# A change to a kernel

A Trainium2 kernel in raw Bass. Each change is traced through the code before it is run; then its result is given, and at the end why.

## The inputs

From the reference program:

~~~python
D_MODEL = 1024
BATCH = 1
SEQ = 256
DEPTH = 2
D_FF = 2816
GDN_HEADS = 8
GDN_DK = 128
GDN_DV = 128
CONV_K = 4
CHUNK = 64
MLA_HEADS = 8
Q_LORA = 384
KV_LORA = 256
QK_NOPE = 128
QK_ROPE = 64
V_HEAD = 128
ROPE_THETA = 10000.0
Q_BLOCK = 128
EPS = 1e-6
N_MOD = 9
GDN_QK = GDN_HEADS * GDN_DK
GDN_V = GDN_HEADS * GDN_DV
GDN_CONV_C = 2 * GDN_QK + GDN_V
MLA_QK = QK_NOPE + QK_ROPE
IN_SIZES = (GDN_CONV_C, GDN_V, GDN_HEADS, GDN_HEADS, Q_LORA, KV_LORA, QK_ROPE, D_MODEL, D_MODEL)
N_IN = GDN_CONV_C + GDN_V + 2 * GDN_HEADS + Q_LORA + KV_LORA + QK_ROPE + 2 * D_MODEL
MEM_LEN = 256
RMS_EPS = 1e-6
NEG_INF = -1e30
FOX_HEAD_DIM = 64
FOX_HEADS = (D_MODEL // 2) // FOX_HEAD_DIM
DIFF_QK_DIM = 64
DIFF_V_DIM = 2 * DIFF_QK_DIM
DIFF_HEADS = (D_MODEL // 2) // DIFF_V_DIM
ATTN_IN_WIDTH = 3 * FOX_HEADS * FOX_HEAD_DIM + FOX_HEADS + DIFF_HEADS * (4 * DIFF_QK_DIM + DIFF_V_DIM)
MLSTM_HEADS = 4
MLSTM_V_DIM = D_MODEL // MLSTM_HEADS
MLSTM_QK_DIM = MLSTM_V_DIM // 2
def setup_inputs(seed=0):
    out = dict(first_inputs(seed))
    for name, value in second_inputs(seed + 1).items():
        if name != "x":
            out[name + "_2"] = value
    return out
def setup_inputs(seed=0):
    import zlib
    import numpy as np
    out = dict(_drawn_inputs(seed))
    spreads = {}
    factors = {'mla_q_lat_gain': 7.07,
     'mla_kv_lat_gain': 3.098,
     'mla_q_norm': 7.186,
     'mla_k_norm': 7.267,
     'mix_norm_2': 4.035,
     'xattn_norm_2': 8.0,
     'mem_norm_2': 8.0,
     'ffn_norm_2': 4.45,
     'diff_lq2_2': 4.779,
     'diff_lk2_2': 8.0,
     'diff_subln_2': 7.915,
     'mlstm_b_i_2': 8.0,
     'mlstm_head_norm_2': 8.0,
     'ffn_conv_b_2': 4.237,
     'final_norm_2': 2.812}
    for name, (base, spread) in spreads.items():
        noise = np.random.default_rng([zlib.crc32(name.encode()), seed]).standard_normal(out[name].shape)
        drawn = base * np.exp(spread * noise) if base else spread * noise
        out[name] = __import__('jax').numpy.asarray(drawn.astype(out[name].dtype))
    for name, factor in factors.items():
        out[name] = (out[name] * factor).astype(out[name].dtype)
    return out
~~~

## The kernel

This version passes the check below. Parts that the changes do not touch are left out, as marked.

~~~python
from contextlib import ExitStack
import math
import numpy as np
import concourse.bass as bass
from concourse import mybir
F32 = mybir.dt.float32
I32 = mybir.dt.int32
ALU = mybir.AluOpType
ACT = mybir.ActivationFunctionType
AXX = mybir.AxisListType.X
P = 128
T = 256
D = 1024
KD = D // P
DEPTH = 2
DFF = 2816
NF = DFF // P
EPS = 1e-6
RING = 5
AHEAD = 3
TPS = 16
# ... lines 22 to 38 left out
SLABS_1 = 33 + 17 + 3 + 8 + 4 + 3 + 2 + 4 + 4 + 33
SLABS_2 = 2 * (9 + 4 + 4 + 16 + 33)
SLABS = DEPTH * SLABS_1 + SLABS_2
ADA = 72
HEAD = 2 * RING
# ... lines 44 to 53 stand in the diff
           q_lat_gain=3, kv_lat_gain=2, qn_nope=1, qn_rope=1, kn_nope=1, kn_rope=1)
_C2 = dict(mix=8, xattn=8, mem=8, ffn=8, cw=3 * 44, cb=44)
_CS = dict(c=8, fox_bf=1, subln=1, mconv=32, b_i=1, b_f=1, head=8, final=8,
           lq1=64, lk1=64, lq2=64, lk2=64)
_CK = dict(ones=128, ident=128, cmask=512, bmask=512, upper=128, levels=7 * 128, rot=128, half=256,
# ... lines 59 to 68 left out
def columns(table):
    at, out = 0, {}
# ... lines 71 to 80 left out
class Count:
    def __init__(self):
        self.seen = {n: 0 for n in EVENTS}
    def value(self, name, more=0):
        return self.seen[name] + more
    def next(self, name, n=1):
        self.seen[name] += n
        return self.seen[name]
def build(nc, wstream, astream, crow, xT, memT, pos, par1, par2, pars, const, outT):
    ctx = ExitStack()
    with ctx:
        def sb(name, shape, dt=F32):
            return ctx.enter_context(nc.sbuf_tensor(name, shape, dt))
        def sem(name):
            return ctx.enter_context(nc.semaphore(name))
        ring = sb("ring", [P, RING, TPS * P])
        x = sb("x", [P, KD, T])
        h = sb("h", [P, KD, T])
        sq = sb("sq", [P, KD, T])
# ... lines 100 to 104 left out
        mulc = sb("mulc", [P, 48])
# ... lines 106 to 116 left out
        arena = sb("arena", [P, 26200])
        psum = ctx.enter_context(nc.psum_tensor("psum", [P, 8, 512], F32))
# ... lines 119 to 128 left out
        def L2(layer, name, j=0):
            a = C2[name][0] + j
            return p2[:, layer, a:a + 1]
        def S(name, j=0):
            a = CS[name][0] + j
            return psm[:, a:a + 1]
        def area(at, *shape):
            n = int(np.prod(shape))
            v = arena[:, at:at + n]
            if len(shape) == 1:
                return v
            names = "abcd"[:len(shape)]
            kw = {m: s for m, s in zip(names, shape)}
# ... lines 142 to 147 stand in the diff
        lat = area(12288, 6, T)
        ba = area(13824, 2, T)
        TMP = 14336
        posi = area(TMP + 2 * T, T).bitcast(I32)
# ... lines 152 to 157 left out
        DT = area(TMP + 6144, 8, P)
        vtok = area(TMP + 7168, 8, P)
        vn = area(TMP + 8192, 8, P)
        RB = area(TMP + 9216, 4, P)
# ... lines 162 to 178 left out
        LB = area(TMP + 6144, 2, 2, 2, T)
# ... lines 180 to 196 left out
        MX, NM, SM, RC = 64, 72, 80, 88
        FC, EM = 96, 112
        LAM = 128
        RT = 132
        def bank(b, n=1, w=512):
            return psum[:, b:b + n, 0:w]
        slab_used = sem("slab_used")
        bank_free = sem("bank_free")
        products_for_dve = sem("products_for_dve")
        products_for_act = sem("products_for_act")
        operands_of_dve = sem("operands_of_dve")
        inputs_for_act = sem("inputs_for_act")
        operands_of_act = sem("operands_of_act")
        functions_for_dve = sem("functions_for_dve")
        sems = dict(operands_of_act=operands_of_act, functions_for_dve=functions_for_dve, operands_of_dve=operands_of_dve, inputs_for_act=inputs_for_act)
        landed = [sem(f"slab_landed{s}") for s in range(RING)]
        ada_landed = [sem(f"ada_landed{s}") for s in range(AHEAD)]
        ada_used = sem("ada_used")
        head_landed = [sem(f"head_landed{b}") for b in range(HEAD)]
        cond_in = sem("cond_in")
        norm_inputs_in = sem("norm_inputs_in")
        squares_summed = sem("squares_summed")
        norm_summed = sem("norm_summed")
        memory_moved = sem("memory_moved")
        conv_done = sem("conv_done")
        silu_done = sem("silu_done")
# ... lines 223 to 228 stand in the diff
        y_out = sem("y_out")
        fills_ready = sem("fills_ready")
        arena_free = sem("arena_free")
        result_ready = sem("result_ready")
        def col(at, b, n=1):
            return small[:, at + b:at + b + n]
# ... lines 235 to 265 left out
        def value_bank(kind, j):
            if kind == "fox":
                return 6 + j // 2 % 2
            if kind == "diff":
                return 6 if j < DH - 1 else 0
# ... lines 271 to 276 stand in the diff
            for b in range(HEAD):
                if b == 1:
                    sp.dma_start(condb[:], crow.broadcast_to((P, D))).then_inc(cond_in, 16)
                    sp.dma_start(x[:], xT).then_inc(norm_inputs_in, 16)
                    sp.dma_start(kst[:], const).then_inc(norm_inputs_in, 16)
                sp.dma_start(ring[:, b // 2, b % 2 * D:(b % 2 + 1) * D], astream[b]).then_inc(head_landed[b], 16)
# ... lines 283 to 288 left out
            for i in range(SLABS):
# ... lines 290 to 295 left out
                if i >= RING:
                    sp.wait_ge(slab_used, i - RING + 1)
                sp.dma_start(ring[:, i % RING], wstream[i]).then_inc(landed[i % RING], 16)
# ... lines 299 to 306 left out
        def _(pool):
# ... lines 308 to 310 left out
            pool.drain().then_inc(fills_ready, 1)
# ... lines 312 to 314 left out
        def _(pe):
            cnt = Count()
            at = [0]
            def slab_wait(i):
                pe.wait_ge(landed[i % RING], 16 * (i // RING + 1))
            def tile_at(slot, t, n=P):
                return ring[:, slot, t * P:t * P + n]
            def fresh():
                pe.wait_ge(bank_free, cnt.value("bank_free"))
            def linear(nt, kt, rhs, event=None, tps=TPS, burst=False, after={}):
                fresh()
                left = nt * kt
                t = 0
                job = 0
                for n in range(nt):
                    if n % 2 == 0:
                        if job >= 3 and not burst:
                            pe.wait_ge(bank_free, cnt.value("bank_free", job - 2))
                        job += 1
                    out = psum[:, (job - 1) % 4, (n % 2) * T:(n % 2 + 1) * T]
                    for k in range(kt):
                        if event and n == 0:
                            pe.wait_ge(sems[event], cnt.next(event))
                        if t == 0:
                            slab_wait(at[0])
                        mm = pe.matmul(out, lhsT=tile_at(at[0] % RING, t), rhs=rhs(k), start=k == 0,
                                       stop=k == kt - 1)
                        t += 1
                        left -= 1
                        if t == tps or left == 0:
                            mm.then_inc(slab_used, 1)
                            at[0] += 1
                            t = 0
                    if n in after:
                        after[n]()
                cnt.seen["bank_free"] += job
            def pairs(rhs, event, after=None):
                cnt.seen[event] += KD
                for s in range(NF):
                    slot = at[0] % RING
                    slab_wait(at[0])
                    if s >= 3:
                        pe.wait_ge(bank_free, cnt.value("bank_free", s - 2))
                    elif s == 0:
                        fresh()
                    for n in range(2):
                        for k in range(KD):
                            if s == 0 and n == 0:
                                pe.wait_ge(sems[event], cnt.value(event, k + 1 - KD))
# ... lines 364 to 366 left out
                    mm.then_inc(slab_used, 1)
# ... lines 368 to 371 left out
            def tokens_out(nslab, lhs):
                fresh()
                for j in range(nslab):
                    slab_wait(at[0])
                    if j >= 3:
                        pe.wait_ge(bank_free, cnt.value("bank_free", j - 2))
                    for t in range(2):
                        for k in range(KD):
                            mm = pe.matmul(psum[:, j % 4, t * T:(t + 1) * T],
                                           lhsT=lhs(k)[:, t * P:(t + 1) * P],
                                           rhs=ring[:, at[0] % RING, k * T:(k + 1) * T], start=k == 0,
                                           stop=k == KD - 1)
# ... lines 384 to 389 stand in the diff
                    mm = pe.matmul(psum[:, 7, 0:T], lhsT=ones, rhs=sq[:, k], start=k == 0, stop=k == kt - 1)
                mm.then_inc(norm_summed, 1)
            def norm():
                pe.wait_ge(squares_summed, cnt.next("squares_summed"))
                pe.matmul(psum[:, 7, 0:T], lhsT=ones, rhs=sq[:, 0], start=True, stop=False)
# ... lines 395 to 398 left out
            def norm_memory():
                pe.wait_ge(squares_summed, cnt.next("squares_summed"))
                pe.matmul(psum[:, 7, 0:T], lhsT=ones, rhs=sqm[:, 0], start=True, stop=True).then_inc(norm_summed, 1)
            def token_roots():
# ... lines 403 to 405 left out
                mm.then_inc(products_for_dve, 1)
            def memory_filler():
                first, base = at[0], 8 * (at[0] > DEPTH * SLABS_1 + SLABS_2 // 2)
                done = [0]
                at[0] += 8
                def fill(kind, tiles):
                    for f in range(done[0], done[0] + tiles):
                        job, a, k = f // TPS, f // KD % 2, f % KD
                        slot = (first + job) % RING
                        if f % TPS == 0:
                            slab_wait(first + job)
                            if f == 0:
                                pe.wait_ge(operands_of_act, cnt.next("operands_of_act"))
                            if job >= 1 and (kind == "diff" or job >= 2):
                                pe.wait_ge(memory_moved, base + (job if kind == "diff" else job - 1))
# ... lines 421 to 424 left out
                        if f % TPS == TPS - 1:
                            mm.then_inc(slab_used, 1)
                    done[0] += tiles
                    if kind == "fox" and done[0] == sum(FILL_FOX):
                        pe.wait_ge(memory_moved, base + done[0] // TPS)
# ... lines 430 to 435 left out
            def attention(kind, fill=None, tiles=()):
                units = heads_plan(kind)
                n = len(units)
                for i in range(n + 2):
# ... lines 440 to 459 left out
                    if 0 <= i - 2 < n:
# ... lines 461 to 463 left out
                        for d in range(len(u["v"][0])):
                            bk = value_bank(kind, j)
# ... lines 466 to 481 left out
            def mixer_filler(layer):
                done = [0]
                base = 16 * layer
# ... lines 485 to 500 left out
            def branch_filler(layer):
                first = at[0]
# ... lines 503 to 577 left out
            def delta_rule(layer, fill):
# ... lines 579 to 584 left out
                for g in range(2):
# ... lines 586 to 630 left out
                    mm.then_inc(products_for_dve, 1)
            def mla(layer, fill):
# ... lines 633 to 641 left out
                slab_wait(at[0])
# ... lines 643 to 648 left out
                mm.then_inc(slab_used, 1)
# ... lines 650 to 667 left out
                mm.then_inc(products_for_dve, 1)
                pe.wait_ge(operands_of_dve, cnt.next("operands_of_dve"))
                attention("mla", branch_filler(layer), FILL_BRANCH)
            def cross(layer):
                linear(8, KD, lambda k: h2[:, k], event="operands_of_dve", after={1: norm})
                fresh()
# ... lines 674 to 681 stand in the diff
                if layer == 0:
                    norm_all(KD)
# ... lines 684 to 690 stand in the diff
                       after={11: latent_norms, 13: decay_columns, 19: lambda: head_sums(4)})
                fill = mixer_filler(layer)
                at[0] += 11
                delta_rule(layer, fill)
                mla(layer, fill)
                linear(8, KD, lambda k: qn[:, k])
# ... lines 697 to 703 stand in the diff
            tokens_out(4, lambda k: h[:, k])
            fresh()
            pe.wait_ge(operands_of_dve, cnt.next("operands_of_dve"))
            for t in range(2):
                pe.transpose(psum[:, 5, t * P:(t + 1) * P], fr[:, 0, t * P:(t + 1) * P], ident)
            rows(fr[:, 0], FH, T).then_inc(products_for_dve, 1)
# ... lines 710 to 725 left out
            rows(fr[:, 0], LH, T).then_inc(products_for_dve, 1)
# ... lines 727 to 740 left out
        def _(act):
            cnt = Count()
            E = nc.scalar.activation
            def log_and_exp():
                nc.scalar.preload_act_table_set("natural_log_exp_and_others")
            def norm(kt, shift=None, dst=None, squared=False, std=std[:]):
                log_and_exp()
                if squared:
                    for k in range(0, kt, 2):
                        act.wait_ge(inputs_for_act, cnt.next("inputs_for_act"))
# ... lines 751 to 760 left out
            def memory_gain(layer):
                a = C2["mem"][0]
                for k in range(KD):
                    last = E(memg[:, k], memx[:, k], ACT.Identity, scale=p2[:, layer, a + k:a + k + 1])
                last.then_inc(operands_of_act, 1)
            def memory_evacuator(layer):
                first = DEPTH * SLABS_1 + layer * (SLABS_2 // 2) + 9 + 4
# ... lines 768 to 799 left out
            def mixer(layer):
                base = layer * SLABS_1
# ... lines 802 to 894 left out
            def attention(kind, evacuate=None, tiles=()):
                units = heads_plan(kind)
                n = len(units)
                for i in range(n + 2):
                    if i < n:
                        b = i % 2
                        act.wait_ge(inputs_for_act, cnt.next("inputs_for_act"))
                        for m in range(len(units[i]["maps"])):
                            for t in range(2):
# ... lines 904 to 906 left out
                                last = E(LB[:, b, m, t], src, ACT.Exp, bias=col(NM, b * 4 + m * 2 + t),
# ... lines 908 to 910 left out
                        if kind == "mlstm":
                            last = E(col(EM, b * 2, 2), col(EM, b * 2, 2), ACT.Exp)
# ... lines 913 to 988 left out
        def _(dve):
            cnt = Count()
            V = nc.vector
            D = dve.drain
            TS, TT, STT = V.tensor_scalar, V.tensor_tensor, V.scalar_tensor_tensor
# ... lines 994 to 1021 left out
                           op1=ALU.mult).then_inc(sems["inputs_for_act" if shifted else "operands_of_dve"], 1)
            def both(v, n=2):
                return v.unsqueeze(1).broadcast_to((v.shape[0], n, T))
            def square_memory():
                dve.wait_ge(mem_in, 16)
                TT(sqm, memx, memx, ALU.mult)
                for n in (4, 2, 1):
                    D()
                    last = TT(sqm[:, 0:n], sqm[:, 0:n], sqm[:, n:2 * n], ALU.add)
                last.then_inc(squares_summed, 1)
            def scale_memory():
                root_of_mean(KD * P, stdm, msm)
                TT(memx, memx, both(stdm, KD), ALU.mult).then_inc(inputs_for_act, 1)
            def token_roots():
                D().then_inc(operands_of_dve, 1)
                dve.wait_ge(products_for_dve, cnt.next("products_for_dve"))
                V.tensor_copy(col(RT, 0, 2), psum[:, 5, 0:P + 1:P])
                D()
            def jobs(nt, kt, tps=TPS, per=2):
                for j in range((nt + per - 1) // per):
                    n = min(per, nt - per * j)
                    last = (per * j + n) * kt - 1
                    dve.wait_ge(slab_used, cnt.value("slab_used", last // tps + 1))
                    yield per * j, n, psum[:, j % 4, 0:n * T].rearrange("p (a t) -> p a t", a=n)
                cnt.seen["slab_used"] += (nt * kt + tps - 1) // tps
            def copy_out(nt, kt, dst, tps=TPS):
                for n0, n, b in jobs(nt, kt, tps):
                    V.tensor_copy(dst(n0, n), b).then_inc(bank_free, 1)
            def residual(nt_kt, gcol, turn=None, scaled_to=None, gain=None):
                D()
                for n0, n, b in jobs(KD, nt_kt):
                    if gcol is None:
                        last = TT(x[:, n0:n0 + n], x[:, n0:n0 + n], b, ALU.add)
                    else:
                        for a in range(n):
                            last = STT(out=x[:, n0 + a], in0=b[:, a], scalar=mulc[:, gcol + n0 + a:gcol + n0 + a + 1],
                                       in1=x[:, n0 + a], op0=ALU.mult, op1=ALU.add)
                    last.then_inc(bank_free, 1)
                    D().then_inc(inputs_for_act, 1)
                    if scaled_to is not None:
                        for k in (n0, n0 + 1):
                            TS(scaled_to[:, k], x[:, k], gain(k), None, ALU.mult).then_inc(operands_of_dve, 1)
                    if turn is not None and n0 < KD - 2:
                        ada_sums(turn + (n0 + 2) * nt_kt // TPS)
                    if n0 < KD - 2:
                        dve.wait_ge(functions_for_dve, cnt.next("functions_for_dve"))
                        if n0 > 0:
                            TT(sq[:, 0:2], sq[:, 0:2], sq[:, n0:n0 + 2], ALU.add)
                        if n0 == KD - 4:
# ... lines 1071 to 1076 stand in the diff
                    if b < HEAD:
                        dve.wait_ge(head_landed[b], 16)
                        w = ring[:, b // 2, b % 2 * KD * P:(b % 2 + 1) * KD * P]
                    else:
                        dve.wait_ge(ada_landed[b % AHEAD], 16 * ((b - HEAD) // AHEAD + 1))
                        w = aring[:, b % AHEAD]
                    STT(out=w, in0=w, scalar=1.0, in1=condb[:], op0=ALU.mult, op1=ALU.mult,
                        accum_out=sums[:, b:b + 1]).then_inc(ada_used, 1)
                    blocks[0] += 1
            def swiglu(turn):
                for s in range(NF):
                    dve.wait_ge(functions_for_dve, cnt.next("functions_for_dve"))
# ... lines 1089 to 1094 stand in the diff
                lo, hi = 24 * n, 24 * n + 16
                TT(mods[:, lo:hi], sums[:, layer * ADA + lo:layer * ADA + hi], p1[:, layer, a + lo:a + hi], ALU.add)
                D()
                a = C1[("norm_ffn1", "norm_mix", "norm_ffn2")[n]][0]
                STT(out=mulc[:, 8 * n:8 * n + 8], in0=mods[:, lo + 8:lo + 16], scalar=1.0,
                    in1=p1[:, layer, a:a + 8], op0=ALU.add, op1=ALU.mult)
# ... lines 1101 to 1109 left out
            def conv_taps(dst, src, taps):
                nt = len(taps)
                first = 4 - nt
                for a in range(2):
                    TS(dst[a], src[:, a, first:first + T], taps[0](a), None, ALU.mult)
                for j in range(1, nt):
                    D()
                    for a in range(2):
                        last = STT(out=dst[a], in0=src[:, a, first + j:first + j + T], scalar=taps[j](a),
                                   in1=dst[a], op0=ALU.mult, op1=ALU.add)
                return last
            def conv_layer(n, tap, dst, turn=None, root=None):
                for n0, _, b in jobs(2 * n, KD):
                    if root is None:
                        V.tensor_copy(cbuf[:, :, 3:3 + T], b).then_inc(bank_free, 1)
                    else:
                        TT(cbuf[:, :, 3:3 + T], b, both(root), ALU.mult).then_inc(bank_free, 1)
                    D()
                    conv_taps([dst[:, n0], dst[:, n0 + 1]], cbuf,
                                               [lambda a, j=j: tap(j, n0 + a) for j in range(4)]).then_inc(inputs_for_act, 1)
# ... lines 1130 to 1132 left out
            def attention(kind, scale, evacuate=None, tiles=()):
                units = heads_plan(kind)
                n = len(units)
                def stage(i):
                    b = i % 2
                    nm = len(units[i]["maps"])
                    dve.wait_ge(products_for_dve, cnt.next("products_for_dve"))
# ... lines 1140 to 1170 left out
                def normalise(i):
# ... lines 1172 to 1196 left out
                    for t in range(2):
                        r = col(RC, b * 4 + t)
                        if kind == "diff":
                            last = STT(out=LB[:, b, 0, t], in0=LB[:, b, 0, t], scalar=r, in1=LB[:, b, 1, t],
                                       op0=ALU.mult, op1=ALU.subtract)
                        else:
                            last = TS(LB[:, b, 0, t], LB[:, b, 0, t], r, None, ALU.mult)
                    last.then_inc(operands_of_dve, 1)
                for i in range(n + 2):
# ... lines 1206 to 1209 left out
                    if 0 <= i - 2 < n and units[i - 2]["out"]:
                        dve.wait_ge(products_for_dve, cnt.next("products_for_dve"))
                        j = i - 2
                        bk = value_bank(kind, j)
                        for d, dst in enumerate(units[j]["out"]):
                            last = V.tensor_copy(dst, psum[:, bk, d * T:(d + 1) * T])
# ... lines 1216 to 1220 left out
            def branch_evacuator(layer):
                first, done = layer * SLABS_1 + 66, [0]
# ... lines 1223 to 1250 left out
            def mixer_inputs(layer):
                base = layer * SLABS_1
# ... lines 1253 to 1299 left out
            def delta_rule(layer):
# ... lines 1301 to 1308 left out
                def product():
                    dve.wait_ge(products_for_dve, cnt.next("products_for_dve"))
                convolve(layer, 8)
                for g in range(2):
# ... lines 1313 to 1315 left out
                    for u in range(8):
                        j, c = u // 2, u % 2
                        last = TS(DT[:, u], rows4[:, j, c * P:(c + 1) * P],
# ... lines 1319 to 1341 left out
                    for s in range(1, 7):
# ... lines 1343 to 1351 left out
                        for a in range(2):
                            product()
                            v = TTI[:, 4 * a:4 * a + 4]
                            last = TT(v, v, one(4 + a), ALU.subtract)
# ... lines 1356 to 1363 left out
                    for j in range(4):
                        last = TS(RB[:, j], psum[:, 0, j * P:(j + 1) * P], DT[:, 2 * j, P - 1:P], None, ALU.mult)
# ... lines 1366 to 1375 left out
                    for j in range(4):
                        bc = BC + 8 + 4 * g + j
                        last = TS(RB[:, j], RB[:, j], small[:, bc:bc + 1], None, ALU.mult)
# ... lines 1379 to 1389 left out
            def mla(layer):
                base = layer * SLABS_1
# ... lines 1392 to 1424 left out
                D().then_inc(inputs_for_act, 1)
# ... lines 1426 to 1429 left out
                dve.wait_ge(products_for_dve, cnt.next("products_for_dve"))
# ... lines 1431 to 1447 left out
            def cross(layer):
                root_of_mean(KD * P)
                for n0, n, b in jobs(8, KD):
                    TT(xq[:, n0:n0 + n], b, both(std[:]), ALU.mult).then_inc(bank_free, 1)
                attention("mem", XSCALE)
                residual(KD, None, scaled_to=h2, gain=lambda k: L2(layer, "ffn", k))
            def conv_ffn(layer):
                root_of_mean(KD * P)
                for s in range(NF):
                    dve.wait_ge(slab_used, cnt.next("slab_used"))
                    TT(cbuf[:, :, 3:3 + T], psum[:, s % 4].rearrange("p (a t) -> p a t", a=2), both(std[:]),
                       ALU.mult).then_inc(bank_free, 1)
# ... lines 1460 to 1463 left out
                    conv_taps([gate4[:, 0], gate4[:, 1]], cbuf,
                              [lambda a, j=j: par("cw", 44 * j + 22 * a) for j in range(3)]).then_inc(inputs_for_act, 1)
                    D()
# ... lines 1467 to 1473 stand in the diff
                D()
                TS(ang, ang, kst[:, CK["freq"][0]:CK["freq"][1]], None, ALU.mult)
                D()
# ... lines 1477 to 1497 left out
                D().then_inc(inputs_for_act, 1)
            dve.wait_ge(functions_for_dve, cnt.next("functions_for_dve"))
# ... lines 1500 to 1502 left out
            TT(sq[:], x[:], x[:], ALU.mult).then_inc(operands_of_dve, 1)
            ada_sums(0)
            dve.wait_ge(inputs_in, 64)
            for layer in range(DEPTH):
                base = layer * SLABS_1
                now[0] = layer
                modulation(layer, 0)
                norm(x, KD, lambda k: mulc[:, k:k + 1], h, squared=True)
                if layer == 0:
                    angles()
                    dve.wait_ge(functions_for_dve, cnt.next("functions_for_dve"))
                swiglu(base)
# ... lines 1515 to 1521 stand in the diff
                gains(layer, 2)
                mixer_inputs(layer)
                delta_rule(layer)
                mla(layer)
                for n0, n, b in jobs(8, KD):
                    v = gates[:, 8 + n0:8 + n0 + n]
                    TT(v, v, b, ALU.mult)
                    D()
# ... lines 1530 to 1542 stand in the diff
            D()
            root_of_mean(KD * P)
            for n0, n, b in jobs(17, KD):
                if n0 < 8:
                    TT(qa[:, n0:n0 + n], b, both(std[:]), ALU.mult).then_inc(bank_free, 1)
                elif n0 < 16:
                    for a in range(2):
                        k2 = 2 * (n0 - 8 + a)
                        TT(kz[0:64, k2], b[0:64, a], std[0:64], ALU.mult)
                        last = TT(kz[64:128, k2 + 1], b[64:128, a], std[64:128], ALU.mult)
                    last.then_inc(bank_free, 1)
                else:
                    TT(fr[:, 0], b[:, 0], std[:], ALU.mult).then_inc(bank_free, 1)
# ... lines 1556 to 1561 left out
            D().then_inc(inputs_for_act, 1)
            token_roots()
            for n0, n, b in jobs(8, KD):
                for t in range(2):
                    r = col(RT, t)
                    if n0 < 4:
                        for e in range(2):
                            last = TS(va[:, t, 2 * n0 + e:2 * n0 + 4:2, 64 * e:64 * e + 64],
                                      b[:, t].rearrange("p (i e d) -> p i e d", i=2, e=2)[:, :, e], r, None, ALU.mult)
                    else:
                        last = TS(vd[:, t, n0 - 4:n0 - 2], b[:, t].rearrange("p (i d) -> p i d", i=2), r, None,
                                  ALU.mult)
                last.then_inc(bank_free, 1)
            dve.wait_ge(functions_for_dve, cnt.next("functions_for_dve"))
# ... lines 1576 to 1581 left out
            V.tensor_copy(fr[:, 0], fr[:, 1]).then_inc(operands_of_dve, 1)
            dve.wait_ge(products_for_dve, cnt.next("products_for_dve"))
# ... lines 1584 to 1594 left out
            D().then_inc(inputs_for_act, 1)
            dve.wait_ge(functions_for_dve, cnt.next("functions_for_dve"))
# ... lines 1597 to 1603 left out
            TT(sq[:, 0:4], d4, d4, ALU.mult).then_inc(operands_of_dve, 1)
# ... lines 1605 to 1607 left out
            TS(d4, d4, 1.0 - LAMBDA_INIT, None, ALU.mult)
            D()
            for _ in range(KD):
                D().then_inc(operands_of_dve, 1)
            cnt.seen["slab_used"] += 8
# ... lines 1613 to 1619 stand in the diff
                if n0 < 16:
                    TT(og[:, n0 - 8:n0 - 6], b, both(std[:]), ALU.mult).then_inc(bank_free, 1)
                else:
                    TT(fr, b, both(std[:]), ALU.mult).then_inc(bank_free, 1)
                    D()
                    TS(fr[:, 0], fr[:, 0], S("b_i"), None, ALU.add)
                    TS(fr[:, 1], fr[:, 1], S("b_f"), None, ALU.add)
            D()
            D().then_inc(inputs_for_act, 1)
            D().then_inc(inputs_for_act, 1)
            token_roots()
            for n0, n, b in jobs(8, KD):
                for t in range(2):
                    last = TS(xv[:, t, n0 * P:n0 * P + T], b[:, t], col(RT, t), None, ALU.mult)
                last.then_inc(bank_free, 1)
            dve.wait_ge(functions_for_dve, cnt.next("functions_for_dve", 4 + 2))
# ... lines 1636 to 1642 left out
            TT(fr[:, 0], fr[:, 0], fr[:, 1], ALU.subtract).then_inc(operands_of_dve, 1)
            dve.wait_ge(products_for_dve, cnt.next("products_for_dve"))
# ... lines 1645 to 1650 left out
            TT(sq[:], h[:], h[:], ALU.mult).then_inc(operands_of_dve, 1)
            inverse_root(sq[:, 0:4], ms8[:, 0:4], rs8[:, 0:4])
            for k in range(KD):
                scaled(h[:, k], h[:, k], S("head", k), sq[:, k // 2])
            D()
            for k in range(KD):
                TT(h[:, k], h[:, k], og[:, k], ALU.mult).then_inc(operands_of_dve, 1)
            cnt.seen["slab_used"] += 8
# ... lines 1659 to 1665 stand in the diff
            D().then_inc(result_ready, 1)
def weight_tiles(w):
    w = np.asarray(w)
    k, n = w.shape
    full = -(-n // P) * P
    if full != n:
        w = np.concatenate([w, np.zeros((k, full - n), w.dtype)], 1)
    return w.reshape(k // P, P, full // P, P).transpose(2, 0, 1, 3)
def slabs_of(*parts, tps=TPS):
    tiles = np.concatenate([p.reshape(-1, P, P) for p in parts])
    n = -(-len(tiles) // tps)
    full = np.zeros((n, TPS, P, P), tiles.dtype)
    for s in range(n):
        part = tiles[s * tps:(s + 1) * tps]
        full[s, :len(part)] = part
# ... lines 1681 to 1686 stand in the diff
    return w.reshape(k // P, P, n // per, per).transpose(2, 1, 0, 3).reshape(n // per, P, k // P * per)
def cols(v):
    v = np.asarray(v).reshape(-1)
    return v.reshape(-1, P).T
def head_col(v):
    v = np.asarray(v).reshape(-1)
    return np.concatenate([v, np.zeros(P - len(v), v.dtype)])[:, None]
def lay_out(i):
    w, ada = [], []
    par1, par2 = [], []
# ... lines 1697 to 1703 stand in the diff
        q, k, v = (weight_tiles(qkv[:, n:n + 1024]) for n in (0, 1024, 2048))
        w.append(slabs_of(*[weight_tiles(t) for t in (b, a, ql, kl, np.concatenate([kp, kp], 1))], k, q))
        fills = slabs_of(v, *[weight_tiles(t) for t in (z, ga, gb)])
        qu = np.asarray(i["mla_w_q_up"][l]).reshape(384, MH, 192)
        w.append(fills[:11])
        w.append(slabs_of(weight_tiles(qu[:, :, :P].reshape(384, -1)), weight_tiles(qu[:, :, P:].reshape(384, -1)),
                          tps=12))
        ku = np.asarray(i["mla_w_kv_up"][l]).reshape(256, MH, 256)
        w.append(slabs_of(weight_tiles(ku[:, :, :P].reshape(256, -1))))
        w.append(fills[11:12])
        w.append(token_slabs(ku[:, :, P:].reshape(256, -1), per=1024))
        w.append(fills[12:])
        w.append(slabs_of(weight_tiles(i["w_branch_a"][l])))
# ... lines 1717 to 1723 stand in the diff
            cols(i["gdn_conv"][l]), head_col(i["gdn_a_log"][l]), head_col(i["gdn_dt_bias"][l]),
            cols(i["gdn_out_gain"][l]), cols(i["mla_q_lat_gain"][l]), cols(i["mla_kv_lat_gain"][l]),
            cols(qn[:P]), cols(np.concatenate([qn[P:], qn[P:]])),
            cols(kn[:P]), cols(np.concatenate([kn[P:], kn[P:]]))], 1))
    for l in range(DEPTH):
        if l == 0:
            win = np.asarray(i["attn_w_in_2"][0])
            at = np.cumsum([0, 512, 512, 512, 8, 512, 512, 512])
# ... lines 1732 to 1735 left out
        else:
            win = np.asarray(i["mlstm_w_in_2"][0])
            at = np.cumsum([0, 1024, 1024, 4, 4, 1024])
# ... lines 1739 to 1743 left out
        w.append(slabs_of(weight_tiles(wkv[:, :D])))
        w.append(token_slabs(wkv[:, D:]))
        w.append(slabs_of(weight_tiles(out)))
        w.append(slabs_of(weight_tiles(i["xattn_wq_2"][l])))
# ... lines 1748 to 1754 stand in the diff
    assert stream.shape == (SLABS, P, TPS * P), stream.shape
    def spread(v):
        return np.broadcast_to(np.asarray(v).reshape(1, -1), (P, np.asarray(v).size))
# ... lines 1758 to 1764 left out
    return dict(wstream=stream, astream=np.concatenate(ada), crow=np.asarray(i["c"]).reshape(1, D), xT=act_layout(i["x"]), memT=act_layout(i["mem_2"]),
                pos=np.asarray(i["positions"]).reshape(1, T).astype(np.int32), par1=np.stack(par1),
                par2=np.stack(par2), pars=pars, const=constants())
# ... lines 1768 to 1801 left out
~~~

## The check

Each version is built for the chip and then run in the instruction-level simulator with its race detector on. The run must end, and the outputs must be finite and agree with the reference within bounds. A version can fail by a data race, a semaphore race, a deadlock, NaN or inf, wrong values, a read of memory that it has not written, or a refusal by the build. The simulator fills memory that was never written with NaN and refuses most reads of bytes that still belong to an earlier tile.

## Change 1, to the kernel above

~~~diff
--- before.py
+++ after.py
@@ -44,10 +44,12 @@
 HEAD_ALL = 16
 def ada_turns():
     turn = {b: 0 for b in range(16)}
-    turn |= {16 + n: 1 + n * 21 // 36 for n in range(36)}
-    turn |= {52 + n: 23 + n // 2 for n in range(20)}
+    turn |= {16 + n: 1 + n // 2 for n in range(44)}
+    turn |= {60 + n: 23 + n * 10 // 12 for n in range(12)}
     turn |= {72 + n: 33 + n // 2 for n in range(12)}
-    turn |= {84 + n: SLABS_1 - 33 + n // 2 for n in range(60)}
+    turn |= {84 + n: SLABS_1 - 36 + n // 2 for n in range(6)}
+    turn |= {90 + n: SLABS_1 - 33 + n // 2 for n in range(44)}
+    turn |= {134 + n: SLABS_1 - 11 + n for n in range(10)}
     return turn
 TURN = ada_turns()
 _C1 = dict(ada_b=72, norm_ffn1=8, norm_mix=8, norm_ffn2=8, conv=96, a_neg=1, dt=1, out_gain=1,
@@ -142,6 +144,9 @@
             return v.rearrange(f"p ({' '.join(names)}) -> p {' '.join(names)}", **kw)
         hidden = area(0, NF, T)
         gate4 = area(6144, 4, T)
+        down_sums = area(7168, 2, 4, 4, P)
+        quads = area(7168 + 4096, 8, P)
+        down_tokens = area(14336, NF // 2, 4, P)
         qkv = area(0, 24, T)
         zg = area(6144, 8, T)
         gates = area(8192, 16, T)
@@ -223,6 +228,7 @@
         fill_moved = sem("fill_moved")
         branch_moved = sem("branch_moved")
         roots_read = sem("roots_read")
+        weights_summed = sem("weights_summed")
         freed = {}
         inputs_in = sem("inputs_in")
         mem_in = sem("mem_in")
@@ -271,6 +277,9 @@
             return 6 + j % 2
         def memory_bank(kind, job):
             return 7 if kind == "diff" else 1 + 2 * (job % 2)
+        first_down = [layer * SLABS_1 + n for layer in range(DEPTH) for n in (22, SLABS_1 - 11)]
+        first_down += [DEPTH * SLABS_1 + (layer + 1) * (SLABS_2 // 2) - 11 for layer in range(DEPTH)]
+        quarter_sums = dict(M1=(0, 0), M2=(0, 1), M6=(0, 2), M5=(2, 0), M7=(2, 1), M3=(1, 0), M4=(3, 0))
         block = ctx.enter_context(nc.Block())
         @block.sync
         def _(sp):
@@ -384,6 +393,52 @@
                     mm.then_inc(slab_used, 1)
                     at[0] += 1
                 cnt.seen["bank_free"] += nslab
+            def down():
+                first = at[0]
+                rounds = first_down.index(first)
+                units = [(p, m) for p in range(KD // 2) for m in range(NF // 2)]
+                for j in range(11):
+                    slot = at[0] % RING
+                    new = down_sums[:, j % 2]
+                    slab_wait(at[0])
+                    if j == 0:
+                        pe.wait_ge(weights_summed, 33 * rounds + 1)
+                    if j == 2:
+                        fresh()
+                    mine = units[4 * j:4 * j + 4]
+                    for p in sorted({p for p, m in mine}):
+                        b = 4 - 4 * (p % 2)
+                        if p >= 2 and mine[0][0] < p or p >= 2 and mine[0][1] == 0:
+                            pe.wait_ge(bank_free, cnt.value("bank_free", p - 1))
+                        for name, (bk, c) in quarter_sums.items():
+                            need = dict(M6=2, M5=2, M7=2, M3=3).get(name, 0)
+                            if need and p == mine[0][0]:
+                                pe.wait_ge(weights_summed, 33 * rounds + 3 * j + need)
+                            out = psum[:, b + bk, c * P:(c + 1) * P]
+                            for u, (q, m) in enumerate(mine):
+                                if q != p:
+                                    continue
+                                x1, x2 = hidden[:, 2 * m], hidden[:, 2 * m + 1]
+                                t = down_tokens[:, m]
+                                w, v = dict(M1=(tile_at(slot, u), x1[:, 0:P]),
+                                            M2=(tile_at(slot, 4 + u), x2[:, 0:P]),
+                                            M3=(new[:, 3, u], x2[:, P:T]),
+                                            M4=(tile_at(slot, 12 + u), t[:, 3]),
+                                            M5=(new[:, 0, u], t[:, 0]),
+                                            M6=(new[:, 2, u], t[:, 1]),
+                                            M7=(new[:, 1, u], t[:, 2]))[name]
+                                mm = pe.matmul(out, lhsT=w, rhs=v, start=m == 0, stop=m == NF // 2 - 1,
+                                               skip_group_check=True)
+                                if m == NF // 2 - 1 and name in ("M6", "M7", "M3", "M4"):
+                                    mm.then_inc(products_for_dve, 1)
+                                    mm = None
+                    if mm is None:
+                        assert j == 10
+                        pe.drain().then_inc(slab_used, 1)
+                    else:
+                        mm.then_inc(slab_used, 1)
+                    at[0] += 1
+                cnt.seen["bank_free"] += KD // 2
             def norm_all(kt, sq=sq):
                 pe.wait_ge(operands_of_dve, cnt.next("operands_of_dve"))
                 for k in range(kt):
@@ -674,8 +729,7 @@
                 attention("mem")
                 linear(8, KD, lambda k: h[:, k])
                 pairs(lambda k: h2[:, k], "operands_of_dve", after=norm)
-                pe.wait_ge(operands_of_dve, cnt.next("operands_of_dve"))
-                linear(8, NF, lambda k: hidden[:, k])
+                down()
             pe.wait_ge(norm_inputs_in, 32)
             pe.wait_ge(fills_ready, 1)
             for layer in range(DEPTH):
@@ -684,7 +738,7 @@
                 else:
                     norm()
                 pairs(lambda k: h[:, k], "operands_of_act")
-                linear(8, NF, lambda k: hidden[:, k])
+                down()
                 norm()
                 freed[layer] = cnt.value("bank_free")
                 linear(24, KD, lambda k: h[:, k], event="operands_of_act",
@@ -697,7 +751,7 @@
                 linear(8, KD, lambda k: gates[:, 8 + k])
                 norm()
                 pairs(lambda k: h[:, k], "operands_of_act")
-                linear(8, NF, lambda k: hidden[:, k])
+                down()
             assert at[0] == DEPTH * SLABS_1, at[0]
             linear(17, KD, lambda k: h[:, k], event="operands_of_dve", after={1: norm, 9: norm_memory})
             token_roots()
@@ -1071,6 +1125,87 @@
                             D()
                             TT(sq[:, 0], sq[:, 0], sq[:, 1], ALU.add).then_inc(squares_summed, 1)
                 D()
+            def token_sums(m, n):
+                v = hidden[:, 2 * m:2 * m + 2 * n].rearrange("p (m j) (l t) -> p m j l t", j=2, l=2)
+                t = down_tokens[:, m:m + n]
+                TT(t[:, :, 0], v[:, :, 0, 1], v[:, :, 0, 0], ALU.subtract)
+                TT(t[:, :, 2], v[:, :, 1, 1], v[:, :, 0, 1], ALU.subtract)
+                D()
+                TT(t[:, :, 1], v[:, :, 1, 1], t[:, :, 0], ALU.subtract)
+                D()
+                TT(t[:, :, 3], t[:, :, 1], v[:, :, 1, 0], ALU.subtract)
+            def weight_sums(first, j):
+                i = first + j
+                w = ring[:, i % RING].rearrange("p (a t) -> p a t", a=4)
+                new = down_sums[:, j % 2].rearrange("p a u t -> p a (u t)")
+                dve.wait_ge(landed[i % RING], 16 * (i // RING + 1))
+                if j >= 2:
+                    dve.wait_ge(slab_used, i - 1)
+                TT(new[:, 0], w[:, 2], w[:, 3], ALU.add)
+                TT(new[:, 1], w[:, 0], w[:, 2], ALU.subtract).then_inc(weights_summed, 1)
+                D()
+                TT(new[:, 2], new[:, 0], w[:, 0], ALU.subtract).then_inc(weights_summed, 1)
+                D()
+                TT(new[:, 3], w[:, 1], new[:, 2], ALU.subtract).then_inc(weights_summed, 1)
+            def before_down(s, first):
+                if s % 4 == 3:
+                    D()
+                    token_sums(s // 2 - 1, 2)
+                if s in (18, 20):
+                    D()
+                    weight_sums(first, s // 2 - 9)
+                if s == NF - 1:
+                    D()
+                    token_sums(s // 2, 1)
+            def down(gcol, turn=None, scaled_to=None, gain=None):
+                def product():
+                    dve.wait_ge(products_for_dve, cnt.next("products_for_dve"))
+                def add_to_x(n, v, last=False):
+                    if gcol is None:
+                        return TT(x[:, n], x[:, n], v, ALU.add)
+                    return STT(out=x[:, n], in0=v, scalar=mulc[:, gcol + n:gcol + n + 1], in1=x[:, n], op0=ALU.mult,
+                               op1=ALU.add)
+                first = cnt.value("slab_used")
+                for j in range(11):
+                    if j + 2 < 11:
+                        weight_sums(first, j + 2)
+                    if j in (2, 5, 8, 10):
+                        n0 = 2 * ((j - 1) // 3) if j < 10 else KD - 2
+                        b = 4 - 4 * (n0 // 2 % 2)
+                        product()
+                        D()
+                        V.tensor_copy(quads[:, 7], psum[:, b, 0:P])
+                        D()
+                        TT(quads[:, 0:5:4], quads[:, 7:8].broadcast_to((P, 2, P)),
+                           psum[:, b, P:3 * P].rearrange("p (a t) -> p a t", a=2), ALU.add)
+                        D()
+                        product()
+                        TT(quads[:, 5:7], quads[:, 4:5].broadcast_to((P, 2, P)),
+                           psum[:, b + 2, 0:2 * P].rearrange("p (a t) -> p a t", a=2), ALU.add)
+                        D()
+                        product()
+                        TT(quads[:, 1:4:2], quads[:, 5:7], psum[:, b + 1:b + 3, 0:P], ALU.add)
+                        D()
+                        add_to_x(n0, quads[:, 0:2].rearrange("p a t -> p (a t)"))
+                        product()
+                        TT(quads[:, 2], quads[:, 6], psum[:, b + 3, 0:P], ALU.subtract).then_inc(bank_free, 1)
+                        D()
+                        add_to_x(n0 + 1, quads[:, 2:4].rearrange("p a t -> p (a t)"))
+                        D().then_inc(inputs_for_act, 1)
+                        if scaled_to is not None:
+                            for k in (n0, n0 + 1):
+                                TS(scaled_to[:, k], x[:, k], gain(k), None, ALU.mult).then_inc(operands_of_dve, 1)
+                    if turn is not None:
+                        ada_sums(turn + j)
+                    if j in (2, 5, 8):
+                        dve.wait_ge(functions_for_dve, cnt.next("functions_for_dve"))
+                        if n0 > 0:
+                            TT(sq[:, 0:2], sq[:, 0:2], sq[:, n0:n0 + 2], ALU.add)
+                        if n0 == KD - 4:
+                            D()
+                            TT(sq[:, 0], sq[:, 0], sq[:, 1], ALU.add).then_inc(squares_summed, 1)
+                cnt.seen["slab_used"] += 11
+                D()
             def ada_sums(turn):
                 while blocks[0] < DEPTH * ADA and TURN[blocks[0]] <= turn:
                     b = blocks[0]
@@ -1089,6 +1224,7 @@
                     cnt.next("slab_used")
                     TT(hidden[:, s], gate4[:, s % 4], psum[:, s % 4, T:2 * T], ALU.mult).then_inc(bank_free, 1)
                     ada_sums(turn + s)
+                    before_down(s, turn + NF)
             def modulation(layer, n):
                 D()
                 a = C1["ada_b"][0]
@@ -1467,7 +1603,7 @@
                     dve.wait_ge(functions_for_dve, cnt.next("functions_for_dve"))
                     STT(out=hidden[:, s], in0=gate4[:, 1], scalar=par("cb", 22), in1=gate4[:, 0], op0=ALU.add,
                         op1=ALU.mult)
-                D().then_inc(operands_of_dve, 1)
+                    before_down(s, DEPTH * SLABS_1 + (layer + 1) * (SLABS_2 // 2) - 11)
             def angles():
                 ang = area(TMP, T)
                 V.tensor_copy(ang, posi)
@@ -1515,7 +1651,7 @@
                 gains(layer, 0)
                 modulation(layer, 1)
                 gains(layer, 1)
-                residual(NF, 24, turn=base + 22)
+                down(24, turn=base + 22)
                 norm(x, KD, lambda k: mulc[:, 8 + k:9 + k], h, squared=True)
                 ada_sums(base + 33)
                 modulation(layer, 2)
@@ -1530,13 +1666,13 @@
                     TT(v, v, gates[:, n0:n0 + n], ALU.add).then_inc(bank_free, 1)
                 if layer == 1:
                     D().then_inc(arena_free, 1)
-                residual(KD, 32)
+                residual(KD, 32, turn=base + SLABS_1 - 37)
                 norm(x, KD, lambda k: mulc[:, 16 + k:17 + k], h, squared=True)
                 swiglu(base + SLABS_1 - 33)
                 if layer == 0:
-                    residual(NF, 40, turn=base + SLABS_1 - 11)
+                    down(40, turn=base + SLABS_1 - 11)
                 else:
-                    residual(NF, 40, scaled_to=h, gain=lambda k: L2(0, "mix", k))
+                    down(40, scaled_to=h, gain=lambda k: L2(0, "mix", k))
                 ada_sums(base + SLABS_1)
             V.memset(kz, 0.0)
             V.memset(va, 0.0)
@@ -1613,7 +1749,7 @@
             residual(KD, None, scaled_to=h2, gain=lambda k: L2(0, "xattn", k))
             cross(0)
             conv_ffn(0)
-            residual(NF, None, scaled_to=h, gain=lambda k: L2(1, "mix", k))
+            down(None, scaled_to=h, gain=lambda k: L2(1, "mix", k))
             root_of_mean(KD * P)
             conv_layer(4, lambda j, n: S("mconv", 8 * j + n), qkv, root=std[:])
             for n0, n, b in ((n0 + 8, n, b) for n0, n, b in jobs(10, KD)):
@@ -1659,7 +1795,7 @@
             residual(KD, None, scaled_to=h2, gain=lambda k: L2(1, "xattn", k))
             cross(1)
             conv_ffn(1)
-            residual(NF, None)
+            down(None)
             root_of_mean(KD * P)
             for k in range(KD):
                 scaled(h[:, k], x[:, k], S("final", k), std[:])
@@ -1681,6 +1817,11 @@
     return full.transpose(0, 2, 1, 3).reshape(n, P, TPS * P)
 def pair_slabs(a, b):
     return slabs_of(np.stack([weight_tiles(a), weight_tiles(b)], 1))
+def quarter_slabs(w):
+    t = weight_tiles(w)
+    n, k = t.shape[:2]
+    units = t.reshape(n // 2, 2, k // 2, 2, P, P).transpose(0, 2, 1, 3, 4, 5).reshape(-1, 4, P, P)
+    return slabs_of(units.reshape(-1, 4, 4, P, P).swapaxes(1, 2))
 def token_slabs(w, per=T):
     w = np.asarray(w)
     k, n = w.shape
@@ -1697,7 +1838,7 @@
     for l in range(DEPTH):
         ada.append(np.asarray(i["ada_w"][l]).T.reshape(ADA, P, D))
         w.append(pair_slabs(i["ffn1_w1"][l], i["ffn1_w3"][l]))
-        w.append(slabs_of(weight_tiles(i["ffn1_w2"][l])))
+        w.append(quarter_slabs(i["ffn1_w2"][l]))
         win = np.asarray(i["w_in"][l])
         at = np.cumsum([0, 3072, 1024, 8, 8, 384, 256, 64, 1024, 1024])
         qkv, z, b, a, ql, kl, kp, ga, gb = (win[:, at[n]:at[n + 1]] for n in range(9))
@@ -1717,7 +1858,7 @@
         w.append(slabs_of(weight_tiles(i["w_branch_b"][l])))
         w.append(slabs_of(weight_tiles(i["w_out"][l])))
         w.append(pair_slabs(i["ffn2_w1"][l], i["ffn2_w3"][l]))
-        w.append(slabs_of(weight_tiles(i["ffn2_w2"][l])))
+        w.append(quarter_slabs(i["ffn2_w2"][l]))
         qn, kn = np.asarray(i["mla_q_norm"][l]), np.asarray(i["mla_k_norm"][l])
         par1.append(np.concatenate([
             cols(i["ada_b"][l]), cols(i["norm_ffn1"][l]), cols(i["norm_mix"][l]), cols(i["norm_ffn2"][l]),
@@ -1748,7 +1889,7 @@
         w.append(slabs_of(weight_tiles(i["xattn_wo_2"][l])))
         up = np.asarray(i["ffn_w_up_2"][l])
         w.append(pair_slabs(up[:, :DFF], up[:, DFF:]))
-        w.append(slabs_of(weight_tiles(i["ffn_w_down_2"][l])))
+        w.append(quarter_slabs(i["ffn_w_down_2"][l]))
         par2.append(np.concatenate([cols(i["mix_norm_2"][l]), cols(i["xattn_norm_2"][l]), cols(i["mem_norm_2"][l]),
                                     cols(i["ffn_norm_2"][l]), cols(i["ffn_conv_w_2"][l]), cols(i["ffn_conv_b_2"][l])], 1))
     stream = np.concatenate(w)
~~~

### Trace

1. The diff, hunk by hunk.
- `ada_turns`: new turns for the ada blocks.
- Areas: `down_sums` (7168 to 11263), `quads` (11264 to 12287), `down_tokens` (14336 to 19967).
- New semaphore `weights_summed`; `first_down` and `quarter_sums`.
- PE `down()` on banks 0-7, seven products per pair of output tiles; its three calls replace `linear(8, NF, ...)`, and the second part loses the `operands_of_dve` wait.
- DVE `token_sums`, `weight_sums`, `before_down`, `down`; `swiglu` gains `before_down`.
- `conv_ffn` loses `D().then_inc(operands_of_dve, 1)` and gains `before_down`.
- Call sites: `residual(NF, ...)` becomes `down(...)`; `residual(KD, 32)` gets a turn.
- Host: `quarter_slabs` for three weights.

2. Is the host order what PE reads? `transpose(0, 2, 1, 3, 4, 5)` gives (p, m, output half, input half), and `swapaxes(1, 2)` makes the tile index 4a+u. So a=0..3 is A11, A12, A21, A22. There are 4·11 = 44 units and 11 slabs, as before. `first_down` holds 22 and SLABS_1-11 per layer, matching the pair slabs followed by 11. Closed.

3. Is the algebra right? Weights: new0=A21+A22, new1=A11-A21, new2=new0-A11, new3=A12-new2. Tokens: t0=B12-B11, t2=B22-B12, t1=B22-t0, t3=t1-B21. DVE forms q0=M1+M2, q4=M1+M6, q5=q4+M5, q6=q4+M7, q1=q5+M3, q3=q6+M5, q2=q6-M4. That is Winograd's form; `quads[:, 0:2]` and `[:, 2:4]` go to the right x tiles. Each TT has one PSUM input. Closed.

4. Do slots and `weights_summed` agree? Each j increments three times, so 33 a round. PE waits 33r+1 at j=0, then 33r+3j+2 and +3. `weight_sums` at j≥2 waits `slab_used` ≥ first+j-1, so PE is done with `down_sums[:, j % 2]`. A ring slot is refilled only after the slab's `slab_used`, which follows the M3 wait on the last sum. At j=10 the last group ends with `mm = None` and `pe.drain()` carries the increment. DVE reaches `weight_sums(2)` after s=18 and s=20 gave sums 0 and 1, and PE needs nothing further for slabs 0 and 1. No cycle is found.

5. Banks and drains. p even takes banks 4-7, p odd 0-3. p=2 starts in j=5 after `bank_free` +1 and p=3 in j=8 after +2. DVE reads bank b after M6 while PE writes b+2, and b+1/b+2 while PE writes b+3. `norm` returns to bank 7 only after `squares_summed`, which follows the p=2 reads. Closed for collisions.

6. Do several sums share a bank while open? M1, M2, M6 all sit in bank b+0; M5 and M7 in b+2. For j=0 and p=0 the order is M1 m=0..3, M2 m=0..3, M6 m=0..3, each `start=m == 0`. The Trainium skill's PSUM page says a first matmul clears the written bits of the whole 2 KiB bank in its quadrants, not just its own columns. So M2's and M6's starts clear M1's bits. At j=1, M1 m=4 has `start=False`, finds clear bits and overwrites: units 0-3 of M1 are lost. M2 is lost likewise through M6's start, and M5 through M7's. M6 and M7 start last and survive. `skip_group_check=True` sits on these very matmuls. For p=1 the first units arrive as (1,0) in j=2, and j=3 meets the same thing. The result is finite wrong sums, visible only when outputs are compared.

7. Who orders `hidden` before PE reads it, now that the operand wait is gone? In `swiglu`, `TT(hidden[:, s], ...).then_inc(bank_free, 1)`: the count itself follows the write. PE j=0 reads hidden 0-7 and j=1 reads 8-15, both after the s=18 sums. Slab j=2 has units (0,8),(0,9),(0,10),(1,0) and reads hidden 16-21; `if j == 2: fresh()` waits for all of the pairs' `bank_free`, hence hidden 21. Closed for swiglu.

8. The same question for `conv_ffn`. There `bank_free` rides on `TT(cbuf[:, :, 3:3 + T], psum[:, s % 4]...)`, before the taps, the ACT step, `dve.wait_ge(functions_for_dve, ...)` and `STT(out=hidden[:, s], ...)`. At s=21 the full count is reached by the cbuf copy, while hidden 21 is written several instructions later. What else could hold PE? Its latest `weights_summed` wait before j=2 is 33r+6 (M3 of j=1), incremented by `before_down(20)`; that covers hidden 0-20 only. In j=2, M1 and M2 have `need` 0. M2 with m=10 takes `x2[:, 0:P]` = hidden[:, 21]. The next wait, 33r+8 for M6, comes after M2 in `quarter_sums` order. `slab_wait` concerns only the weight DMA. So the PE read of hidden[:, 21] and the DVE write of it are unordered.

9. Is that a window or only a formality? After the increment DVE does three taps on two tiles, drains, waits for ACT, then writes. PE after `fresh()` has M1 m=8,9,10 and M2 m=8,9 before the read. PE plausibly gets there first, and no semaphore makes it otherwise. It occurs in both `conv_ffn` rounds.

10. Do token sums have the same gap? `token_sums(10, 1)` at s=21 precedes `weight_sums(first, 2)` in `down`, and M6, M5, M7, M3, M4 of j=2 all come after wait 33r+8. Closed; only M2's raw operand escapes. The lines that allocate `xq` and other arena tiles are left out, so overlap with `down_tokens` is not settled.

11. Weighing. Two faults stand: lost partial sums in shared banks, seen only at the final comparison, and an unordered access to hidden[:, 21] in the second part, which the race detector can report during the run. The race rests on printed waits alone and is on every schedule unordered, so it should be met before outputs are compared. The forecast is a data race, with wrong values as the next candidate.

Verdict before the run: it fails with a data race (chance of passing: 3 in 100).

### Result

The version failed with a data race.

~~~text
RaceCondition: Single-core race (core 0)
READ(arena) without proper synchronization with prior op WRITE(arena) which is DVE instruction #1990, but this READ is only synchronized with DVE instructions through #1983.
Prior Instruction I-15124 : DVE TensorScalarPtr wait:S[functions_for_dve]>=217 out=[dt.float32@arena_set+5376:[[26200, 128], [1, 256]]] in=[dt.float32@arena_set+6400:[[26200, 128], [1, 256]], dt.float32@p2_set+207:[[416, 128], [1, 1]], dt.float32@arena_set+6144:[[26200, 128], [1, 256]]] op0=AluOpType.add reverse0=False op1=AluOpType.mult reverse1=False apply_transpose=False is_tensor_scalar_addr=False is_scalar_tensor_tensor=True is_tensor_tensor_scan=False negate_second_output=False 
Current Instruction I-8346 :  PE Matmult out=[dt.float32@psum_set+2176:[[4096, 128], [1, 128]]] in=[dt.float32@arena_set+5376:[[26200, 128], [1, 128]], dt.float32@ring_set+8960:[[10240, 128], [1, 128]]] start_tensor_calc=False stop_tensor_calc=True tile_size=(128, 128) tile_position=(0, 0) 
~~~

## Trying a fix

Step 8 found it: I-8346 is M2 with m=10, reading arena+5376, `hidden[:, 21]`, while I-15124, DVE #1990, writes it; PE is synchronized through #1983. The second part needs its dropped signal back, awaited at `j == 2`. Step 6's shared-bank starts are mended too.

~~~diff
--- before.py
+++ after.py
@@ -394,5 +394,5 @@
                     at[0] += 1
                 cnt.seen["bank_free"] += nslab
-            def down():
+            def down(event=None):
                 first = at[0]
                 rounds = first_down.index(first)
@@ -406,4 +406,6 @@
                     if j == 2:
                         fresh()
+                        if event:
+                            pe.wait_ge(sems[event], cnt.next(event))
                     mine = units[4 * j:4 * j + 4]
                     for p in sorted({p for p, m in mine}):
@@ -428,5 +430,5 @@
                                             M6=(new[:, 2, u], t[:, 1]),
                                             M7=(new[:, 1, u], t[:, 2]))[name]
-                                mm = pe.matmul(out, lhsT=w, rhs=v, start=m == 0, stop=m == NF // 2 - 1,
+                                mm = pe.matmul(out, lhsT=w, rhs=v, start=m == 0 and c == 0, stop=m == NF // 2 - 1,
                                                skip_group_check=True)
                                 if m == NF // 2 - 1 and name in ("M6", "M7", "M3", "M4"):
@@ -730,5 +732,5 @@
                 linear(8, KD, lambda k: h[:, k])
                 pairs(lambda k: h2[:, k], "operands_of_dve", after=norm)
-                down()
+                down("operands_of_dve")
             pe.wait_ge(norm_inputs_in, 32)
             pe.wait_ge(fills_ready, 1)
@@ -1605,4 +1607,5 @@
                         op1=ALU.mult)
                     before_down(s, DEPTH * SLABS_1 + (layer + 1) * (SLABS_2 // 2) - 11)
+                D().then_inc(operands_of_dve, 1)
             def angles():
                 ang = area(TMP, T)
~~~

The drain's increment follows the write of `hidden[:, 21]`, and PE takes it before slab 2. No cycle arises: DVE needs only finished pair slabs to reach it, and the next `operands_of_dve` increments follow PE's products. With `c == 0`, M1 and M5 alone clear shared banks; M2, M6 and M7 overwrite clear bits, then accumulate. The remaining risks are arena overlap on left-out lines and the rounding of the seven-product form; a pass is more likely than not. Chance of passing: 77 in 100.

The patched version passed the check.

The run confirms that the restored drain and wait order the write of `hidden[:, 21]` before PE's slab 2, and that both mends together give values within bounds; the patched version was not run on a chip. The patch cures the race. To reach the restored drain, DVE needs more than finished pair slabs: it also waits for `functions_for_dve` and, in `weight_sums`, for the first two down slabs to land. The ACT lines are left out, and the pass shows that neither wait closes a cycle there. The patch gives up a little overlap: M1 and M2 of slab 2 also wait for the last token sums. The `start` hunk was not tested alone, so it is not proven by itself.

## Why change 1 failed

The rule comes from the message and the code: a PE read must be ordered after the DVE write of the same bytes. Before change 1, `D().then_inc(operands_of_dve, 1)` after the last STT and PE's matching wait gave that order. In `conv_ffn`, `bank_free` rides on the `cbuf` copy, before the taps, so `fresh()` cannot stand in for them.

The result on a chip could be wrong: the Trainium skill's overview says engines run in parallel and order only through semaphores, so M2 can read stale `hidden[:, 21]`.

The trace in hindsight. Step 8 decided it: 33r+6 covers hidden 0-20, and the next wait, 33r+8, comes after M2. Step 9's "PE plausibly gets there first" is a guess about timing that the message does not support: it names the write as the prior operation, and its complaint is that nothing orders the two.

Step 6's second fault stood in the failing version, but no run took it to a comparison. The patched version lacks it: `start=m == 0 and c == 0` leaves one clearing matmul per shared bank for each pair of output tiles, and the later sums in other columns overwrite on clear bits, as the Trainium skill's PSUM page describes.

Step 7 rested on left-out lines for the `bank_free` total of `pairs`. The overlap doubt of step 10 is settled for the simulator by the patched version, which keeps the same areas.

To carry over. When a change drops an explicit operand wait and leans on a bank-release count instead, check at each producer whether that increment follows the write of the operand itself, as in `swiglu`, or only the reading of the bank, as in `conv_ffn`.
